# A change to a kernel

A Trainium2 kernel in raw Bass. Each change is traced through the code before it is run; then its result is given, and at the end why.

## The inputs

From the reference program:

~~~python
D_MODEL = 1024
BATCH = 1
SEQ = 512
DEPTH = 1
DEC_BATCH = 8
DEC_SEQ = 16
PAST_LEN = 1024
CHUNK = 64
GLA_BLOCK = 16
EPS = 1e-6
SSD_HEADS = 16
SSD_HEAD_DIM = 64
SSD_INNER = SSD_HEADS * SSD_HEAD_DIM
SSD_GROUPS = 2
SSD_STATE = 128
SSD_CONV = 4
SSD_CONV_DIM = SSD_INNER + 2 * SSD_GROUPS * SSD_STATE
GLA_HEADS = 4
GLA_DK = 128
GLA_DV = 256
GLA_RANK = 16
GLA_TAU = 16.0
ML_HEADS = 4
ML_DK = 256
ML_DV = 256
ML_INNER = ML_HEADS * ML_DV
FFN_HIDDEN = -(-8 * D_MODEL // (3 * 256)) * 256
IN_SPLITS = (SSD_INNER, SSD_CONV_DIM, SSD_HEADS,
             GLA_HEADS * GLA_DK, GLA_HEADS * GLA_DK, GLA_HEADS * GLA_DV,
             GLA_HEADS * GLA_DV, GLA_RANK,
             ML_HEADS * ML_DK, ML_HEADS * ML_DK, ML_INNER,
             ML_HEADS, ML_HEADS, ML_INNER,
             3 * D_MODEL)
IN_DIM = sum(IN_SPLITS)
kernel_name = 'gated_parallel_ssd_gla_mlstm_stream_step'
~~~

The reference program's inputs, by name, type and shape:

~~~text
x_prompt: float32 [1, 512, 1024]
x_sample: float32 [8, 16, 1024]
c_prompt: float32 [1, 1024]
c_sample: float32 [8, 1024]
state_ssd_conv: float32 [1, 8, 3, 1536]
state_ssd: float32 [1, 8, 16, 64, 128]
state_gla: float32 [1, 8, 4, 128, 256]
state_mlstm_c: float32 [1, 8, 4, 256, 256]
state_mlstm_n: float32 [1, 8, 4, 256]
state_mlstm_m: float32 [1, 8, 4]
w_ada: float32 [1, 1024, 6144]
b_ada: float32 [1, 6144]
g_pre_mix: float32 [1, 1024]
g_post_mix: float32 [1, 1024]
g_pre_ffn: float32 [1, 1024]
g_post_ffn: float32 [1, 1024]
w_in: float32 [1, 1024, 12840]
ssd_conv_w: float32 [1, 4, 1536]
ssd_conv_b: float32 [1, 1536]
ssd_dt_bias: float32 [1, 16]
ssd_a_log: float32 [1, 16]
ssd_d: float32 [1, 16]
ssd_norm: float32 [1, 1024]
gla_w_gate: float32 [1, 16, 512]
gla_b_gate: float32 [1, 512]
gla_norm: float32 [1, 1024]
ml_b_i: float32 [1, 4]
ml_b_f: float32 [1, 4]
ml_b_o: float32 [1, 1024]
ml_norm: float32 [1, 1024]
b_branch: float32 [1, 3072]
w_br_ssd: float32 [1, 1024, 1024]
w_br_gla: float32 [1, 1024, 1024]
w_br_ml: float32 [1, 1024, 1024]
w_out: float32 [1, 1024, 1024]
w_ffn_gate: float32 [1, 1024, 2816]
w_ffn_up: float32 [1, 1024, 2816]
w_ffn_down: float32 [1, 2816, 1024]
~~~

## The kernel

This version passes the check below. Parts that the changes do not touch are left out, as marked.

~~~python
from contextlib import ExitStack
import numpy as np
import concourse.bass as bass
from concourse import mybir
F32 = mybir.dt.float32
F32R = mybir.dt.float32r
BF16 = mybir.dt.bfloat16
ALU = mybir.AluOpType
ACT = mybir.ActivationFunctionType
AX = mybir.AxisListType.X
P = 128
D = 1024
KT = D // P
SEQ, DEC_B, DEC_S = 512, 8, 16
T = SEQ + DEC_B * DEC_S
NT = T // P
NPT = SEQ // P
HALF = T // 2
NSTREAM = 1 + DEC_B
# ... lines 20 to 24 left out
FF = 2816
EPS = 1e-6
NEG = -1e30
CB = 512
# ... lines 29 to 104 left out
ADA_FIRST = 2 * D // CB
ADA_ALL = 6 * D // CB
QUADS = 4
# ... lines 108 to 113 left out
def load_modulation(sp, dst, mod, part, sem, sample):
    src = mod[:, part * D:(part + 1) * D]
    src = over(src[1:NSTREAM], 1, DEC_S) if sample else rows_of(src[0], P)
    sp.dma_start(dst, src).then_inc(sem, 16)
# ... lines 118 to 122 left out
        if self.shared is None or name in self.single:
# ... lines 124 to 151 left out
class Projection:
# ... lines 153 to 156 left out
        self.nc, self.m, self.chunks, self.units = nc, m, chunks, order
        self.pt, self.pm, self.gt = pt, pm, gt
        E = m.sem
# ... lines 160 to 162 left out
        self.acc = m.ps("acc", [P, 2, 512])
        self.tm_out = m.sb("tm_out", [P, self.RING, CW])
        self.cm_out = m.sb("cm_out", [P, self.RING, HALF])
        self.hi_done, self.lo_done, self.acc_full = E("hi_done"), E("lo_done"), E("acc_full")
# ... lines 167 to 174 left out
    def tabulate(self):
        U, N = len(self.units), len(self.chunks)
        self.first, self.final = [None] * N, [None] * N
        self.ring, self.nth, self.bank, self.rank = [], [], [], []
# ... lines 179 to 192 left out
        self.slot, self.load_count, counts, std = [], [], [0] * 4, []
        self.splits, self.loads = [[] for _ in range(U)], [[] for _ in range(U)]
        u_out = self.first[self.first_of("out")]
        self.blocks, self.free_at, held, at = {}, {}, [None] * 8, None
        for n, c in enumerate(self.chunks):
# ... lines 198 to 207 left out
            if c.how in ("wino", "down"):
                if at is None:
                    at = 4 * self.slot[std[-2]]
                    held = [self.final[std[-2 if b // 4 == at // 4 else -1]] for b in range(8)]
# ... lines 212 to 252 left out
    def load(self, sp, n):
        s = self.slot[n]
        before = [k for k in range(n) if self.slot[k] == s]
# ... lines 256 to 258 left out
        for d, w, src in self.chunks[n].pieces:
            dst = raw[:, :, d:d + w] if self.chunks[n].how != "down" else \
                raw.rearrange("p (k c) w -> p k (c w)", k=2)[:, d:d + w]
            sp.dma_start(dst, src).then_inc(self.loaded[s], 16)
    def width(self, n):
        return P if self.chunks[n].how == "small" else CW
    def split_hi(self, act, n, q):
# ... lines 266 to 269 left out
        if q == 0:
            act.wait_ge(self.loaded[s], self.load_count[n])
            before = [j for j in range(n) if self.slot[j] == s]
            if before:
                act.wait_ge(self.acc_full, self.final[before[-1]] + 1)
            elif s >= 2:
                act.wait_ge(self.acc_full, self.first[self.first_of("out")])
# ... lines 277 to 297 left out
    def block_hi(self, act, n, q):
        if q == 0:
            act.wait_ge(self.loaded[self.slot[n]], self.load_count[n])
        act.wait_ge(self.acc_full, self.free_at[n, q])
# ... lines 302 to 310 left out
    def out(self, u):
        b = self.bank[u]
        return self.acc[:, b] if b < 2 else self.mx[:, b - 2]
    def unit_out(self, n, x):
        return self.out(self.first[n] + x)[:, 0:HALF]
    def multiply(self, pe, u):
# ... lines 317 to 337 left out
        if c.kind == "CM":
            half, j = (x // 2, x % 2) if c.how == "up" else (x % 2, x // 2)
            tok, col = slice(half * HALF, (half + 1) * HALF), slice(j * P, (j + 1) * P)
# ... lines 341 to 347 left out
        else:
            tok = slice(x * P, (x + 1) * P)
# ... lines 350 to 354 left out
        last.then_inc(self.acc_full, 1)
# ... lines 356 to 362 left out
    def act_unit(self, act, u):
# ... lines 364 to 374 left out
        acc, read = self.out(u), self.read[self.bank[u]]
        if c.how in self.CM:
            out = self.cm_out[:, self.ring[u] % self.RING, :]
            act.wait_ge(self.acc_full, u + 1)
# ... lines 379 to 385 left out
        elif c.how in ("copy_tm", "silu_tm"):
            out = self.tm_out[:, self.ring[u] % self.RING, :]
            act.wait_ge(self.acc_full, u + 1)
# ... lines 389 to 391 left out
            else:
                nc.scalar.activation(out, acc[:, 0:CW], ACT.Tanh, scale=0.5).then_inc(self.tanh_done, 1)
        elif c.how == "small":
            act.wait_ge(self.acc_full, u + 1)
            nc.scalar.activation(self.small_cm[:, x * HALF:(x + 1) * HALF], acc[0:SMALL, 0:HALF], ACT.Copy
                                 ).then_inc(read, 1)
        elif c.how == "conv" and u >= 2:
            act.wait_ge(self.acc_full, u + 1)
            self.conv.take(act, c.dst + x // 2, x % 2, acc, read)
        elif c.how == "out":
            act.wait_ge(self.acc_full, u + 1)
# ... lines 403 to 405 left out
        elif c.how == "up" and x % 2 == 0:
            act.wait_ge(self.acc_full, u + 1)
            self.ffn.gate(act, self.nth[u] // 2, acc[:, 0:HALF], read)
    def act_late(self, act, u):
        how = self.how(u)
        if how == "bias_tm":
            out = self.tm_out[:, self.ring[u] % self.RING, :]
            self.evicted(act, u)
            self.nc.scalar.activation(out, out, ACT.Tanh, scale=0.5).then_inc(self.biased, 1)
# ... lines 415 to 436 left out
    def dve_unit(self, dve, u):
# ... lines 438 to 442 left out
        acc, read = self.out(u), self.read[self.bank[u]]
# ... lines 444 to 447 left out
        elif c.how == "bias_tm":
            out = self.tm_out[:, self.ring[u] % self.RING, :]
            dve.wait_ge(self.acc_full, u + 1)
# ... lines 451 to 455 left out
        elif c.how == "merge":
            self.dve_late(dve, u - 1)
            dve.wait_ge(self.acc_full, u + 1)
            self.merge.add(dve, self.nth[u], acc[:, 0:HALF], read)
        elif c.how == "up" and x % 2 == 1:
            dve.wait_ge(self.acc_full, u + 1)
# ... lines 462 to 483 left out
    def landed(self, eng, kinds, last):
        for kind in kinds:
            stored, hows = (self.tm_stored, self.TM) if kind == "tm" else (self.cm_stored, self.CM)
            total = sum(self.how(u) in hows for u in range(last))
            for r in range(self.RING):
                if total > r:
                    eng.wait_ge(stored[r], 16 * ((total - r + self.RING - 1) // self.RING))
# ... lines 491 to 498 left out
    def take_early(self, act, u):
        n, x = self.units[u]
        act.wait_ge(self.acc_full, u + 1)
# ... lines 502 to 517 left out
class Head(Stage):
# ... lines 519 to 521 left out
        self.nc, self.m, self.mx, self.ident, self.proj, self.conv = nc, m, mx, consts("ident"), proj, conv
# ... lines 523 to 537 left out
        E = self.m.sem
# ... lines 539 to 553 left out
    def act_start(self, act):
        E, nc = self.m.sem, self.nc
# ... lines 556 to 558 left out
        for t in range(NT + 1):
            if t < NT:
                act.wait_ge(E("x_in%d" % t), 16)
                nc.scalar.activation(self.junk[:], self.x[:, t], ACT.Square, accum_out=self.stat[:, t, 0:1])
                act.drain().then_inc(E("squared"), 1)
# ... lines 564 to 572 left out
        for part, k in self.ORDER:
# ... lines 574 to 576 left out
            else:
                at = (slice(None), k, slice(0, HALF) if part == 0 else slice(HALF, SEQ))
                last = nc.scalar.activation(self.hi[at], self.xt[at], ACT.Identity, bias=self.mods[:, 0, k, 0:1],
                                            scale=self.mods[:, 1, k, 0:1])
# ... lines 581 to 584 left out
    def pool_start(self, pool):
        E, nc, stat = self.m.sem, self.nc, self.stat
        nc.gpsimd.memset(self.power[:], -0.5)
        pool.drain()
        for t in range(NT):
            pool.wait_ge(E("squared"), t + 1)
# ... lines 591 to 595 left out
        E, nc = self.m.sem, self.nc
# ... lines 597 to 643 left out
        E, nc = self.m.sem, self.nc
# ... lines 645 to 679 left out
class Convolution(Stage):
# ... lines 681 to 685 left out
        self.nc, self.m, self.ident, self.mx = nc, m, consts("ident"), mx
# ... lines 687 to 698 left out
        E = m.sem
# ... lines 700 to 704 left out
    def load_rows(self, act):
        NH = self.NH
        for r0, r1, src in ((0, NH, 0), (NH, NH + 4, 1), (NH + 4, self.NR, 2)):
            act.dma_start(self.rows[r0:r1, :], self.sources[src]).then_inc(self.rows_in, 16)
        r = 0
        for src in self.br_rows:
            n = src.shape[0] // P
            act.dma_start(self.bias_rows[r:r + n, :], src.rearrange("(c p) -> c p", p=P)).then_inc(self.rows_in, 16)
# ... lines 713 to 745 left out
    def dve(self, dve, step):
# ... lines 747 to 751 left out
        col = self.cols[:, c, :]
# ... lines 753 to 760 left out
        for dst, src in parts:
# ... lines 762 to 817 left out
class Ssd(Stage):
# ... lines 819 to 828 left out
        self.nc, self.m, self.consts, self.masks, self.mx = nc, m, consts, masks, mx
# ... lines 830 to 862 left out
        E = self.m.sem
# ... lines 864 to 873 left out
        E = self.m.sem
        sp.wait_ge(E("y_ready"), i + 1)
        sp.dma_start(self.y_out[i * P:(i + 1) * P, :], self.y[:, i % 2]).then_inc(E("y_out%d" % (i % 2)), 16)
    def load_params(self, sp):
        for k, src in enumerate(self.params):
            sp.dma_start(self.par[:, k, :], rows_of(src, P)).then_inc(self.m.sem("par_in"), 16)
    def sp(self, sp, step):
        E, kind = self.m.sem, step[0]
        if kind == "a" and (step[2] == 0 if step[1] else step[2] == 1):
# ... lines 883 to 887 left out
            sp.dma_start(self.z[:], self.pm[i * P:(i + 1) * P, S_Z:S_Z + D]).then_inc(E("z_in"), 16)
# ... lines 889 to 912 left out
        E, nc = self.m.sem, self.nc
# ... lines 914 to 923 left out
    def act_squares(self, act, gi):
        E, i, g = self.m.sem, gi // 2, gi % 2
# ... lines 926 to 928 left out
        act.drain().then_inc(E("squared"), 1)
    def act(self, act, step):
        E, nc, sm, kind = self.m.sem, self.nc, self.sm, step[0]
        if step == ("prep", 0):
# ... lines 933 to 938 left out
            nc.scalar.activation(self.par[:, 1, :], self.par[:, 1, :], ACT.Copy, scale=-1.0).then_inc(E("par"), 1)
# ... lines 940 to 979 left out
        E, i = self.m.sem, qi // 4
# ... lines 981 to 987 left out
        E = self.m.sem
# ... lines 989 to 998 left out
        E, i, g = self.m.sem, gi // 2, gi % 2
# ... lines 1000 to 1003 left out
        E, i, g = self.m.sem, gi // 2, gi % 2
# ... lines 1005 to 1012 left out
        E, i, g = self.m.sem, gi // 2, gi % 2
# ... lines 1014 to 1018 left out
        E, i, g = self.m.sem, gi // 2, gi % 2
# ... lines 1020 to 1025 left out
        E = self.m.sem
# ... lines 1027 to 1031 left out
    def dve(self, dve, step):
        E, nc, sm, kind = self.m.sem, self.nc, self.sm, step[0]
# ... lines 1034 to 1103 left out
        elif kind == "turn":
            own = lambda ap, a: ap.rearrange("p (c a t) -> p c a t", c=4, a=2)[:, :, a, :]
            tok = slice(self.LAST * P, NT * P)
# ... lines 1107 to 1129 left out
    def pool_root(self, pool, i):
        E, nc, sq = self.m.sem, self.nc, self.sq[:, i % 2]
        pool.wait_ge(E("squared"), 2 * i + 2)
# ... lines 1133 to 1136 left out
        E, kind = self.m.sem, step[0]
# ... lines 1138 to 1142 left out
        E, nc = self.m.sem, self.nc
# ... lines 1144 to 1148 left out
        nc.tensor.matmul(out, self.masks("ident"), over(self.masks("negst" + late), 1, 4), start=True, stop=False)
# ... lines 1150 to 1155 left out
        E, i, g = self.m.sem, gi // 2, gi % 2
# ... lines 1157 to 1167 left out
    def pe(self, pe, step):
        E, nc, sm, kind = self.m.sem, self.nc, self.sm, step[0]
        H, cut, mx = self.H, NPT * self.H, self.mx
# ... lines 1171 to 1187 left out
        elif kind == "a":
            _, i, g = step
            gi, tok = 2 * i + g, slice(i * P, (i + 1) * P)
# ... lines 1191 to 1263 left out
class Gla(Stage):
# ... lines 1265 to 1273 left out
        self.nc, self.m, self.consts, self.mx, self.small_cm = nc, m, consts, mx, small_cm
# ... lines 1275 to 1301 left out
    def out(self, h):
        return self.mx[:, 4 + h // 2, (h % 2) * self.V:(h % 2 + 1) * self.V]
# ... lines 1304 to 1310 left out
        E = self.m.sem
# ... lines 1312 to 1315 left out
    def load(self, sp, i):
        E, s, tok = self.m.sem, i % 2, slice(i * P, (i + 1) * P)
        if i >= 2:
            sp.wait_ge(E("done"), i - 1)
        sp.dma_start(self.qk[:, s].rearrange("p a h t -> p (a h) t"), self.q_rows[:, :, tok]).then_inc(E("in%d" % s), 16)
        sp.dma_start(self.v[:, s], self.pm[tok, S_GV:S_GV + D]).then_inc(E("in%d" % s), 16)
    def load_gr(self, sp, i):
        E, s, tok = self.m.sem, i % 2, slice(i * P, (i + 1) * P)
# ... lines 1324 to 1327 left out
        sp.dma_start(self.gr[:, s], self.pm[tok, S_GR:S_GR + D]).then_inc(E("gr_in%d" % s), 16)
# ... lines 1329 to 1332 left out
        E = self.m.sem
# ... lines 1334 to 1336 left out
        E, kind = self.m.sem, step[0]
# ... lines 1338 to 1372 left out
    def act_squares(self, act, i):
        E = self.m.sem
# ... lines 1375 to 1379 left out
        act.drain().then_inc(E("squared"), 1)
    def act(self, act, step):
        E, nc, kind = self.m.sem, self.nc, step[0]
# ... lines 1383 to 1419 left out
    def pool_root(self, pool, i):
        E, nc, sq = self.m.sem, self.nc, self.sq
        pool.wait_ge(E("squared"), i + 1)
# ... lines 1423 to 1426 left out
        E, nc, kind, W = self.m.sem, self.nc, step[0], self.W
# ... lines 1428 to 1456 left out
        E, nc, n = self.m.sem, self.nc, self.NL[i]
# ... lines 1458 to 1477 left out
        E, nc, n = self.m.sem, self.nc, self.NL[i]
# ... lines 1479 to 1489 left out
        E = self.m.sem
# ... lines 1491 to 1500 left out
    def dve(self, dve, step):
        E, nc, kind, H = self.m.sem, self.nc, step[0], self.H
# ... lines 1503 to 1516 left out
        elif kind == "tile":
            for i, t in self.active(step):
                n = self.NL[i]
                if t == 0:
# ... lines 1521 to 1523 left out
                    nc.vector.tensor_tensor(self.att[:, i % 2], self.heads(self.mx[:, 0, :]),
                                            over(self.consts("ident"), 1, H), ALU.mult).then_inc(E("diag_read"), 1)
# ... lines 1526 to 1562 left out
        E, nc, kind, H, V = self.m.sem, self.nc, step[0], self.H, self.V
# ... lines 1564 to 1590 left out
    def pe_tile(self, pe, i, t):
        E, nc, n, H = self.m.sem, self.nc, self.NL[i], self.H
        qk, v, ident = self.qk[:, i % 2], self.v[:, i % 2], self.consts("ident")
# ... lines 1594 to 1648 left out
class Mlstm(Stage):
# ... lines 1650 to 1652 left out
    G, F, MI, WI, EM, WT, DC, DEN, REC = range(9)
# ... lines 1654 to 1662 left out
        self.nc, self.m, self.consts, self.masks, self.mx, self.small_tm = nc, m, consts, masks, mx, small_tm
# ... lines 1664 to 1690 left out
        E = self.m.sem
# ... lines 1692 to 1696 left out
    def load(self, sp, i):
        E, s, tok = self.m.sem, i % 2, slice(i * P, (i + 1) * P)
        sp.dma_start(self.qk[:, s].rearrange("p a h t -> p (a h) t"), self.q_rows[:, :, tok]).then_inc(E("in%d" % s), 16)
        sp.dma_start(self.ve[:, s, :, 0:self.V], self.pm[tok, S_MV:S_MV + D].rearrange("t (h v) -> t h v", h=self.H)
                     ).then_inc(E("in%d" % s), 16)
    def load_so(self, sp, i):
        E = self.m.sem
# ... lines 1704 to 1707 left out
        sp.dma_start(self.so[:], self.pm[i * P:(i + 1) * P, S_MO:S_MO + D]).then_inc(E("so_in"), 16)
# ... lines 1709 to 1716 left out
        E = self.m.sem
# ... lines 1718 to 1720 left out
        E, kind, H = self.m.sem, step[0], self.H
# ... lines 1722 to 1770 left out
    def act_squares(self, act, i):
        E = self.m.sem
# ... lines 1773 to 1775 left out
        for h in range(self.H):
            self.nc.scalar.activation(self.junk[:, h], self.y[:, h * self.V:(h + 1) * self.V], ACT.Square,
                                      scale=self.sm[:, i % 2, self.REC, h:h + 1], accum_out=self.sq[:, 0, h:h + 1])
        act.drain().then_inc(E("squared"), 1)
    def act(self, act, step):
        E, nc, kind, H = self.m.sem, self.nc, step[0], self.H
# ... lines 1782 to 1790 left out
        elif kind == "wts":
# ... lines 1792 to 1806 left out
            for b in range(2):
# ... lines 1808 to 1810 left out
                nc.scalar.activation(self.k_tm[:, 2 * b:2 * b + 2, :], self.mx[:, 3 + b, :].rearrange(
                    "p (h k) -> p h k", h=2), ACT.Copy, scale=self.K_SCALE).then_inc(E("k_tm"), 1)
# ... lines 1813 to 1843 left out
    def pool_root(self, pool, i):
        E, nc, sq = self.m.sem, self.nc, self.sq
        pool.wait_ge(E("squared"), i + 1)
# ... lines 1847 to 1858 left out
        E, nc, sm = self.m.sem, self.nc, self.sm[:, i % 2]
# ... lines 1860 to 1874 left out
        E = self.m.sem
# ... lines 1876 to 1885 left out
        E, nc, kind, H = self.m.sem, self.nc, step[0], self.H
# ... lines 1887 to 2001 left out
        self.nc.tensor.matmul(out, self.masks("ident"), over(self.masks(mask + late), 1, self.H), start=True, stop=False)
        for h in range(self.H):
            last = self.nc.tensor.matmul(out[:, h * P:(h + 1) * P], over(k[:, h], 1, P), self.consts("ident"),
                                         start=False, stop=(h == self.H - 1))
        return last
    def pe(self, pe, step):
        E, nc, kind, H, mx = self.m.sem, self.nc, step[0], self.H, self.mx
        ident = self.consts("ident")
# ... lines 2010 to 2145 left out
class AdaRest(Stage):
    NG = (ADA_ALL - ADA_FIRST) // QUADS
# ... lines 2148 to 2150 left out
        self.mx, self.ident, self.mod_cols, self.g_cols = mx, consts("ident"), mod_cols, g_cols
        self.nc, self.m, self.c_t, self.mod, self.acc = nc, m, c_t, mod, mx[:, 5, :]
# ... lines 2153 to 2159 left out
    def over(self, eng):
        eng.wait_ge(self.stored, 16 * QUADS * self.NG)
# ... lines 2162 to 2168 left out
    def sp(self, sp, step):
# ... lines 2170 to 2182 left out
        if n + 1 == self.NG * KT:
            sp.wait_ge(self.row_done, self.NG)
            for g in range(self.NG):
                for j in range(QUADS):
                    c = (ADA_FIRST + g * QUADS + j) * CB
                    sp.dma_start(self.mod[:, c:c + CB], self.rows[j * 32:j * 32 + NSTREAM, g, :]).then_inc(self.stored, 16)
# ... lines 2189 to 2193 left out
    def pe(self, pe, step):
        if step[0] == "cols":
            pe.wait_ge(self.row_done, self.NG)
# ... lines 2197 to 2211 left out
    def dve(self, dve, step):
# ... lines 2213 to 2221 left out
        if n % KT == KT - 1:
            g = n // KT
            dve.wait_ge(self.b_in, 16 * QUADS * self.NG)
# ... lines 2225 to 2234 left out
        self.nc, self.m, self.mx, self.ident = nc, m, mx, consts("ident")
        self.small_cm, self.small_tm, self.last_unit, self.proj = small_cm, small_tm, last_unit, proj
# ... lines 2237 to 2254 left out
class Merge(Stage):
# ... lines 2256 to 2258 left out
        self.nc, self.m, self.mx, self.ident = nc, m, mx, consts("ident")
        self.ys, self.gt, self.norm_cols, self.proj, self.first = ys, gt, norm_cols, proj, first
# ... lines 2261 to 2264 left out
        proj.raw_x = m.sb("raw_x", [P, 2, KT, CW])
# ... lines 2266 to 2273 left out
        E = self.m.sem
# ... lines 2275 to 2279 left out
        E = self.m.sem
# ... lines 2281 to 2295 left out
        E = self.m.sem
# ... lines 2297 to 2305 left out
    def free(self, eng, i):
        if i == 1:
            eng.wait_ge(self.proj.acc_full, self.first)
        if i == 2:
            eng.wait_ge(self.proj.acc_full, self.unit_of(1, 0))
    def act(self, act, step):
        E = self.m.sem
# ... lines 2313 to 2316 left out
        for k in range(KT):
            last = self.nc.scalar.activation(self.yt[i][0][:, k, t * P:(t + 1) * P],
                                             self.mx[:, 2 * (n % 2) + k // 4, (k % 4) * P:(k % 4 + 1) * P], ACT.Copy,
                                             scale=self.norm_cols[:, i * KT + k:i * KT + k + 1])
        last.then_inc(E("yt_hi"), 1)
    def dve(self, dve, step):
        E = self.m.sem
# ... lines 2324 to 2340 left out
        E, nc = self.m.sem, self.nc
# ... lines 2342 to 2353 left out
    def split(self, nth):
        c = nth % 16
        at = (slice(None), c // 2, slice((c % 2) * HALF, (c % 2 + 1) * HALF))
        return self.acts[0][at], self.acts[1][at], self.merged[at]
    def split_hi(self, act, nth):
        E = self.m.sem
        hi, _, src = self.split(nth)
        act.wait_ge(E("summed"), nth - 16 + 1)
        act.wait_ge(self.proj.acc_full, self.unit_of(2, 0))
        self.nc.scalar.activation(hi, src, ACT.Copy).then_inc(E("m_hi"), 1)
    def split_lo(self, dve, nth):
        E = self.m.sem
        hi, lo, src = self.split(nth)
        dve.wait_ge(E("m_hi"), nth - 32 + 1)
        self.nc.vector.tensor_tensor(lo, src, hi.bitcast(F32), ALU.subtract).then_inc(E("m_lo"), 1)
class Norm(Stage):
    STEPS = [(k, t) for t in range(NT) for k in ("root", "sum", "scale", "turn")]
    def __init__(self, nc, m, consts, mx, mod, g_post, x_rows, mod_cols, acts, proj, x1_rows):
        self.x1_rows = x1_rows
        self.nc, self.m, self.mx, self.ident = nc, m, mx, consts("ident")
        self.mod, self.g_post, self.x_rows, self.mod_cols, self.acts, self.proj = mod, g_post, x_rows, mod_cols, acts, proj
        self.mix, self.res = m.sb("mix", [P, 2, D]), m.sb("res", [P, D])
        m.sb("rest", [P, 2, D])
        with ExitStack() as after:
            own = Ctx(nc, after, "")
            self.f1, self.temps = own.sb("ff_f1", [P, 2, 2, T], F32R), own.sb("ff_temps", [P, 8, HALF])
        self.yf = m.sb("yf", [P, KT, T])
        self.h, self.junk = m.sb("h", [P, D]), m.sb("junk", [P, D])
# ... lines 2382 to 2385 left out
        self.gate, self.g_rows = m.sb("gate", [P, 2, D]), m.sb("g_rows", [P, D])
# ... lines 2387 to 2394 left out
        E = self.m.sem
# ... lines 2396 to 2399 left out
        E, (kind, t) = self.m.sem, step
# ... lines 2401 to 2418 left out
    def act(self, act, step):
        E, nc, (kind, t) = self.m.sem, self.nc, step
        if kind == "root":
            act.drain()
            nc.scalar.activation(self.junk[:], self.mix[:, t % 2], ACT.Square, accum_out=self.stat[:, t, 0:1])
            act.drain().then_inc(E("squared"), 1)
        elif kind == "sum":
            act.wait_ge(E("x1"), t + 1)
            nc.scalar.activation(self.junk[:], self.mix[:, t % 2], ACT.Square, accum_out=self.stat[:, t, 3:4])
            act.drain().then_inc(E("squared"), 1)
# ... lines 2429 to 2435 left out
    def pool(self, pool, step):
        E, nc, (kind, t) = self.m.sem, self.nc, step
# ... lines 2438 to 2441 left out
        if kind in ("root", "sum"):
            a, eps = (0, 4 * EPS) if kind == "root" else (3, EPS)
            pool.wait_ge(E("squared"), 2 * t + (kind == "sum") + 1)
            nc.gpsimd.tensor_scalar(self.stat[:, t, a + 1:a + 2], self.stat[:, t, a:a + 1], 1.0 / D, eps, ALU.mult, ALU.add)
# ... lines 2446 to 2448 left out
    def dve(self, dve, step):
        E, nc, (kind, t) = self.m.sem, self.nc, step
        if kind == "sum":
# ... lines 2452 to 2458 left out
            nc.vector.scalar_tensor_tensor(mix, mix, self.stat[:, t, 2:3], self.gate[:, 0 if t < NPT else 1], ALU.mult,
# ... lines 2460 to 2463 left out
        elif kind == "scale":
# ... lines 2465 to 2468 left out
        elif kind == "turn":
            n = 1 if t < NPT else DEC_B
            s = slice(0, 1) if t < NPT else slice(1, NSTREAM)
# ... lines 2472 to 2481 left out
            for q in range(2):
                at = (slice(None), slice(4 * q, 4 * q + 4), slice(t * P, (t + 1) * P))
# ... lines 2484 to 2486 left out
    def pe(self, pe, step):
        E, nc, (kind, t) = self.m.sem, self.nc, step
# ... lines 2489 to 2491 left out
        for q in range(2):
            if t >= 2:
                pe.wait_ge(E("tr_read"), 2 * (t - 2) + q + 1)
            for k in range(4):
                last = nc.tensor.transpose(self.mx[:, 2 * (t % 2) + q, k * P:(k + 1) * P],
                                           self.h[:, (4 * q + k) * P:(4 * q + k + 1) * P], self.ident)
# ... lines 2498 to 2500 left out
class Ffn(Stage):
    NG = FF // P
    STEPS = [("turned", k) for k in range(5)] + [("start", 0), ("rows", 0), ("x1", 0)] + [("last", t) for t in range(NT)]
    FIRST = 3
    P1, U, V, W, G0, G1, F0, F1 = range(8)
    HELD = 3
    def __init__(self, nc, m, norm, mod, g_post, y_rows, proj):
        self.nc, self.m, self.norm, self.mod, self.g_post, self.y_rows, self.proj = nc, m, norm, mod, g_post, y_rows, proj
        proj.read += [m.sem("read%d" % b) for b in range(2, 8)]
        self.t_hi, self.t_lo = m.sb("t_hi", [P, 4, 4, HALF], F32R), m.sb("t_lo", [P, 4, 4, HALF], F32R)
        self.total = m.sb("total", [P, NT, D])
        self.fs, self.s1, self.temps = (proj.f0, norm.f1), proj.s1, norm.temps
        self.sg, self.f = norm.sg, proj.mo_bias[:, 0:2 * HALF].rearrange("p (s t) -> p s t", s=2)
        spare = [c for c in proj.chunks if c.how == "down"][-2]
        self.spare = proj.chunks.index(spare)
        self.gate_rows = proj.raw[:, proj.slot[self.spare]].rearrange("p (v k) c -> p v (k c)", v=2)
        self.gp = norm.h
        raw = proj.raw[:, 1 - proj.slot[self.spare]].rearrange("p (v k) c -> p v (k c)", v=2)
        yf, temps = norm.yf[:].rearrange("p k t -> p (k t)"), self.temps[:].rearrange("p a c -> p (a c)")
        self.x1 = [yf[:, 0:D], yf[:, D:2 * D], raw[:, 0], raw[:, 1], temps[:, 8 * HALF - D:]]
    def over(self, eng):
        pass
    def sp(self, sp, step):
        if step[0] == "start":
            self.sp_start(sp)
        elif step[0] == "x1":
            self.norm.x1_stored(sp, NT)
            sp.wait_ge(self.proj.acc_full, self.proj.first[self.spare + 1] + 1)
            for t in range(NT):
                sp.dma_start(self.x1[t], self.norm.x1_rows[t * P:(t + 1) * P, :]).then_inc(self.m.sem("x1_in%d" % t), 16)
# ... lines 2531 to 2533 left out
        E = self.m.sem
# ... lines 2535 to 2539 left out
        E = self.m.sem
# ... lines 2541 to 2549 left out
    def product(self, k, n, x):
        return self.f[:, k % 2] if self.proj.chunks[n].how == "up" else self.temps[:, self.F1 if x // 2 else self.F0]
    def split_hi(self, act, k, n, x):
        E = self.m.sem
# ... lines 2554 to 2557 left out
        if j >= 4:
            act.wait_ge(E("down"), 10 * (j // 2 - 1))
        self.nc.scalar.activation(self.place(0, n, x), self.product(k, n, x), ACT.Copy).then_inc(E("f_hi"), 1)
    def split_lo(self, dve, k, n, x):
        E = self.m.sem
# ... lines 2563 to 2565 left out
    def sum(self, dve, n, q):
        E, nc, proj = self.m.sem, self.nc, self.proj
        X = lambda i, l: proj.quarter(n, i, l)
        if q == 0:
            dve.wait_ge(proj.loaded[proj.slot[n]], proj.load_count[n])
# ... lines 2571 to 2583 left out
    def multiply_quarter(self, pe, n, x, out, acc_full):
        nc, (hi, lo) = self.nc, self.norm.acts
        whi, wlo = self.proj.block(self.proj.hi, n, x), self.proj.block(self.proj.lo, n, x)
        second = slice(HALF, 2 * HALF)
        if x in (1, 0, 5):
            ks, tok = (slice(4, 8), slice(0, HALF)) if x == 0 else (slice(0, 4), slice(0, HALF)) if x == 1 else \
                (slice(4, 8), second)
            ahi, alo = hi[:, ks, tok], lo[:, ks, tok]
# ... lines 2592 to 2595 left out
        for k in range(4):
            nc.tensor.matmul(out, wlo[:, k], ahi[:, k], start=(k == 0), stop=False)
            nc.tensor.matmul(out, whi[:, k], alo[:, k], start=False, stop=False)
            last = nc.tensor.matmul(out, whi[:, k], ahi[:, k], start=False, stop=(k == 3))
        last.then_inc(acc_full, 1)
    def act_quarter(self, act, u, n, x, acc, read):
        E, nc, w = self.m.sem, self.nc, self.proj.chunks[n].dst - self.FIRST
        if x == 1:
# ... lines 2604 to 2607 left out
            act.wait_ge(self.proj.acc_full, u + 1)
            nc.scalar.activation(self.temps[:, self.P1], acc, ACT.Copy)
            act.drain().then_inc(read, 1)
        elif x in (3, 6):
            half = x // 4
            act.wait_ge(E("quarter"), 3 * w + (3 if half else 1))
            g = self.temps[:, self.G0 + half]
            nc.scalar.activation(g, g, ACT.Silu)
            act.drain().then_inc(E("silu"), 1)
    def dve_quarter(self, dve, u, n, x, acc, read):
        E, nc, proj, w = self.m.sem, self.nc, self.proj, self.proj.chunks[n].dst - self.FIRST
        bank, free = lambda q: proj.unit_out(n, q), lambda q: proj.read[WINO_BANK[q]]
        add = lambda out, a, b: nc.vector.tensor_tensor(self.temps[:, out], a, self.temps[:, b], ALU.add)
# ... lines 2621 to 2624 left out
        elif x == 4:
            dve.wait_ge(proj.acc_full, u + 1)
            add(self.U, bank(4), self.P1).then_inc(free(4), 1)
            dve.drain().then_inc(E("quarter"), 1)
            add(self.W, bank(2), self.U)
            dve.drain()
        elif x == 5:
            dve.wait_ge(proj.acc_full, u + 1)
            add(self.G1, bank(5), self.W).then_inc(free(5), 1)
            dve.drain().then_inc(E("quarter"), 1)
        elif x == 6:
            dve.wait_ge(proj.acc_full, u + 1)
            add(self.V, bank(6), self.U).then_inc(free(6), 1)
            dve.drain()
            add(self.F0, bank(3), self.V).then_inc(free(3), 1)
            add(self.F1, bank(2), self.V).then_inc(free(2), 1)
            dve.drain()
            for half in range(2):
                dve.wait_ge(E("silu"), 2 * (w + self.FIRST) + half + 1)
                f = self.temps[:, self.F0 + half]
                nc.vector.tensor_tensor(f, f, self.temps[:, self.G0 + half], ALU.mult)
                dve.drain().then_inc(E("product"), 1)
    def multiply(self, pe, nth, n, x, out, acc_full):
        E, nc = self.m.sem, self.nc
        i, t, c = nth // 10, x // 2, x % 2
# ... lines 2650 to 2665 stand in the diff
        part = self.total[:, x // 2, (x % 2) * CB:(x % 2 + 1) * CB]
        if x < self.HELD and not final:
            return
        dve.wait_ge(self.proj.acc_full, u + 1)
        if x < self.HELD:
            nc.vector.tensor_copy(part, acc).then_inc(read, 1)
        elif nth < 10:
            nc.vector.tensor_copy(part, acc).then_inc(read, 1)
        else:
            nc.vector.tensor_tensor(part, part, acc, ALU.add).then_inc(read, 1)
        if x == 9:
            dve.drain().then_inc(E("down"), 10)
        if final:
            dve.drain().then_inc(E("tile"), 1)
            if x % 2 == 1:
                self.gated(dve, x // 2)
    def pe(self, pe, step):
        pass
    def sp_start(self, sp):
        E = self.m.sem
        sp.wait_ge(self.proj.lo_done, self.proj.index[self.spare, 1] + 1)
        sp.dma_start(self.gp[:], rows_of(self.g_post, P)).then_inc(E("gate_in"), 16)
        for v in range(2):
            load_modulation(sp, self.gate_rows[:, v, :], self.mod, 5, E("gate_in"), v == 1)
    def dve_start(self, dve):
        dve.wait_ge(self.m.sem("gate_in"), 48)
        for v in range(2):
            self.nc.vector.tensor_tensor(self.gate_rows[:, v], self.gate_rows[:, v], self.gp[:], ALU.mult)
        dve.drain()
    T_PARTS = ((0, 0), (0, 1), (1, 1), (1, 0))
    def t_part(self, k):
        l, half = self.T_PARTS[k]
        return self.norm.yf[:, 4 * l:4 * l + 4, half * HALF:(half + 1) * HALF]
    def act_turned(self, act, k):
        E = self.m.sem
        if k == 4:
            return
        act.wait_ge(self.proj.acc_full, self.proj.first[self.proj.first_of("up")])
        act.wait_ge(E("t"), k + 1)
        self.nc.scalar.activation(self.t_hi[:, k], self.t_part(k), ACT.Copy).then_inc(E("t_hi"), 1)
    def dve_turned(self, dve, k):
        E, part = self.m.sem, self.t_part
        if k == 0:
            dve.wait_ge(self.norm.m.sem("hi"), 2 * NT)
        if k < 4:
            a, b = ((1, 0), (2, 1), (2, 0), (3, 2))[k]
            dve.drain()
            self.nc.vector.tensor_tensor(part(k), part(a), part(b), ALU.subtract).then_inc(E("t"), 1)
        if k:
            dve.wait_ge(E("t_hi"), k)
            self.nc.vector.tensor_tensor(self.t_lo[:, k - 1], part(k - 1), self.t_hi[:, k - 1].bitcast(F32), ALU.subtract
                                         ).then_inc(E("t_lo"), 1)
    def act(self, act, step):
        if step[0] == "turned":
            return self.act_turned(act, step[1])
        if step[0] != "last":
            return
        t = step[1]
# ... lines 2724 to 2731 stand in the diff
        if step[0] != "last":
            return
        t = step[1]
        E, nc, stat = self.m.sem, self.nc, self.norm.stat
        pool.wait_ge(E("squared"), 2 * t + 1)
        nc.gpsimd.tensor_scalar(stat[:, t, 3:4], stat[:, t, 0:1], 1.0, EPS, ALU.mult, ALU.add)
        pool.drain()
        pool.wait_ge(E("squared"), 2 * t + 2)
        nc.gpsimd.tensor_tensor(stat[:, t, 4:5], stat[:, t, 3:4], stat[:, t, 1:2], ALU.add)
        pool.drain()
        nc.gpsimd.tensor_tensor(stat[:, t, 2:3], stat[:, t, 4:5], self.norm.power[:], ALU.pow).then_inc(E("root"), 1)
    def dve(self, dve, step):
        t = step[1]
        E, nc, y = self.m.sem, self.nc, self.total[:, t]
        if step[0] == "turned":
            return self.dve_turned(dve, t)
        if step[0] == "rows":
            return self.dve_start(dve)
        if step[0] != "last":
            return
        dve.wait_ge(E("root"), t + 1)
        dve.wait_ge(E("x1_in%d" % t), 16)
        for c in range(2):
            col = slice(c * CB, (c + 1) * CB)
            nc.vector.scalar_tensor_tensor(y[:, col], self.slot(t)[:, col], self.norm.stat[:, t, 2:3],
                                           self.x1[t][:, col], ALU.mult, ALU.add).then_inc(E("y"), 1)
    def slot(self, t):
        return self.norm.junk[:] if t % 2 else self.gp[:]
    def gated(self, dve, t):
        if t >= 2:
            dve.wait_ge(self.m.sem("y"), 2 * (t - 1))
        self.nc.vector.tensor_tensor(self.slot(t), self.total[:, t], self.gate_rows[:, 0 if t < NPT else 1], ALU.mult)
        dve.drain()
    def sp_tile(self, sp, t):
        E = self.m.sem
        for c in range(2):
            col = slice(c * CB, (c + 1) * CB)
            sp.wait_ge(E("y"), 2 * t + c + 1)
            sp.dma_start(self.y_rows(t)[:, col], self.total[:, t, col]).then_inc(E("stored"), 16)
def spread(plan, stage, steps, units, apart=None):
    done = 0
    for n, u in enumerate(units):
        plan.append((None, u))
        upto = (n + 1) * len(steps) // len(units)
# ... lines 2776 to 2781 left out
def lead(plan, stage, units):
    for n, u in enumerate(units):
        plan.append((None, u))
        if n == len(units) - 3:
            plan.append((stage, "early"))
def layer(nc, products, consts, masks, act_hi, act_lo, proj, a, outs, c_t, mod, scratch, shared, x_rows, y_rows):
# ... lines 2788 to 2790 left out
    mx = products.enter_context(nc.psum_tensor("mx", [P, 6, 512], F32))
# ... lines 2792 to 2803 left out
    with ExitStack() as keep:
# ... lines 2805 to 2808 left out
        x_tm, b_tm, bc_cm = k.sb("x_tm", [P, NT, D]), k.sb("b_tm", [P, NT, 2 * SSD_N]), k.sb("bc_cm", [P, 4, T])
# ... lines 2810 to 2836 left out
    with ExitStack() as own:
        area(own, "no_").sb("yt", [P, 2, KT, T])
        norm = Norm(nc, area(own, "no_", last), consts, mx, mod, a["g_post_mix"][0], x_rows, mod_cols, (act_hi, act_lo),
                    proj, ys[0])
    with ExitStack() as own:
        ffn = Ffn(nc, area(own, "ff_", last, ("stored",)), norm, mod, a["g_post_ffn"][0], y_rows, proj)
# ... lines 2843 to 2847 left out
    ssd.PREV, gla.PREV, mlstm.PREV, merge.PREV, norm.PREV = (conv, ada, small), (ssd,), (gla,), (mlstm,), (merge,)
    proj.mo_bias_in = sems.sem("mo_bias")
    proj.head, proj.conv, proj.merge, proj.norm, proj.ffn, proj.mx = head, conv, merge, norm, ffn, mx
    plan = [(ada, "early")]
    for u in range(u_z):
        plan.append((None, u))
        n, x = proj.units[u]
# ... lines 2855 to 2879 left out
    for u in range(u_out, len(proj.units)):
        plan.append((None, u))
        v = u - u_out - 3
        plan += [(norm, s) for k, s in enumerate(norm.STEPS) if v == 4 * (k // 4) + k % 4]
        v = u - len(proj.units) + 10
# ... lines 2885 to 2887 left out
    assert [u for s, u in plan if s is None] == list(range(len(proj.units)))
    for stage in (conv, ada, small, ssd, gla, mlstm, merge, norm, ffn):
        assert [x for s, x in plan if s is stage and x != "early"] == list(stage.STEPS), stage
    early_starts = [s for s, x in plan if x == "early"]
    def enter(eng, stage):
        stage.begin(eng)
        if stage in (mlstm, norm):
# ... lines 2895 to 2907 left out
    with nc.Block() as block:
# ... lines 2909 to 2927 left out
        def _(pool):
            head.pool_start(pool)
            for stage, x in plan:
# ... lines 2931 to 2933 left out
                elif stage is not None:
# ... lines 2935 to 2939 left out
                    if stage is norm and x == stage.STEPS[0]:
# ... lines 2941 to 2956 left out
        def _(sp):
            head.sp_start(sp)
            for stage, x in plan:
# ... lines 2960 to 2964 left out
                else:
# ... lines 2966 to 2972 left out
                    if stage is merge and x == merge.STEPS[NT]:
                        norm.load_gates(sp)
# ... lines 2975 to 2978 left out
def projection_chunks(a):
# ... lines 2980 to 2983 left out
    chunks.insert(4, Chunk("CM", "small", [(0, RANK, cols(w, C_GLR, RANK)), (RANK, SSD_H, cols(w, C_DT, SSD_H)),
                                        (RANK + SSD_H, 8, cols(w, C_MI, 8))], units=2))
    for kind, how, col, dst, count in (("TM", "silu_tm", C_Z, S_Z, 4), ("CM", "copy_cm", C_GQ, R_GQ, 4),
# ... lines 2987 to 2989 left out
        chunks += [Chunk(kind, how, [(0, CW, cols(w, col + n * CW))], dst + n * CW) for n in range(count)]
# ... lines 2991 to 2998 left out
    def up(j):
        at["up", j] = len(chunks)
        chunks.append(Chunk("CM", "up" if j < Ffn.FIRST else "wino",
                            [(k * P, P, cols(a[name][0], j * P, P)) for k, name in enumerate(("w_ffn_gate", "w_ffn_up"))], j,
                            units=4 if j < Ffn.FIRST else 7))
    def down(i):
        rows = a["w_ffn_down"][0][2 * i * P:2 * (i + 1) * P, :].rearrange("(k p) n -> p k n", p=P)
        chunks.append(Chunk("TM", "down", [(0, 2, rows)], i, units=10))
# ... lines 3007 to 3010 left out
    for j in range(2, pairs):
        up(j)
        order += [(at["up", j], x) for x in range(7 if j >= Ffn.FIRST else 4)]
        if j % 2 == 0 and j < pairs - 2:
            order += down(j // 2 - 1)
    order += down(pairs // 2 - 2) + down(pairs // 2 - 1)
    return chunks, order
def build(nc, a, outs):
    with ExitStack() as stack:
        g = Ctx(nc, stack, "")
        scratch = lambda name, shape: nc.dram_tensor(name, shape, F32, kind="Internal").ap()
        mod = scratch("mod", [NSTREAM, 6 * D])
        pt, pm, gt = scratch("pt", [R_ALL, T]), scratch("pm", [T, S_ALL]), scratch("gt", [3 * D, T])
        ys = scratch("ys", [3, T, D])
# ... lines 3025 to 3032 left out
        def x_rows(t):
            return a["x_prompt"][0, t * P:(t + 1) * P, :] if t < NPT else \
                a["x_sample"].rearrange("b s d -> (b s) d")
        def y_rows(t):
            return outs[0][0, t * P:(t + 1) * P, :] if t < NPT else outs[1].rearrange("b s d -> (b s) d")
# ... lines 3038 to 3046 left out
        proj = Projection(nc, m, chunks, order, pt, pm, gt)
        branch = lambda c: [n for n in range(3) if c is chunks[proj.first_of("merge") + 4 * n + c.dst // CW]][0]
        proj.acts = lambda c: proj.merge.yt[branch(c)] if c.how == "merge" else own
        small_cm, small_tm = m.sb("small_cm", [SMALL, T]), m.sb("small_tm", [P, NT, SMALL])
        proj.mo_bias = m.sb("mo_bias", [P, D])
        proj.br_bias, norm_cols = m.sb("br_bias", [P, 3 * KT]), m.sb("norm_cols", [P, 3 * KT])
        g_cols, mod_cols = m.sb("g_cols", [P, KT]), m.sb("mod_cols", [P, 2, KT, NSTREAM])
        pre_cols, mods = m.sb("pre_cols", [P, KT]), m.sb("mods", [P, 2, KT, NSTREAM])
        proj.small_cm, proj.f0, proj.s1 = small_cm, f0, s1
# ... lines 3056 to 3078 left out
~~~

## The check

Each version is built for the chip and then run in the instruction-level simulator with its race detector on. The run must end, and the outputs must be finite and agree with the reference within bounds. A version can fail by a data race, a semaphore race, a deadlock, NaN or inf, wrong values, a read of memory that it has not written, or a refusal by the build. The simulator fills memory that was never written with NaN and refuses most reads of bytes that still belong to an earlier tile.

## Change 1, to the kernel above

~~~diff
--- before.py
+++ after.py
@@ -2650,16 +2650,33 @@
         pe.wait_ge(E("f_lo"), 4 * (i + 1))
         tok, col = slice(t * P, (t + 1) * P), slice(c * CB, (c + 1) * CB)
         f = self.fs[i % 2]
+        begun = self.begun(i, x)
+        if begun:
+            pe.wait_ge(E("down"), 10 * i)
+            nc.tensor.matmul(out, self.norm.ident, self.total[:, t, col], start=True, stop=False)
         for k in range(2):
             whi, wlo = (self.proj.block(part, n, k)[:, col] for part in (self.proj.hi, self.proj.lo))
             held = x < self.HELD
-            nc.tensor.matmul(out, f[:, 0, k, tok], wlo, start=(k == 0 and not (held and i)), stop=False)
+            nc.tensor.matmul(out, f[:, 0, k, tok], wlo, start=(k == 0 and not (held and i) and not begun), stop=False)
             nc.tensor.matmul(out, f[:, 1, k, tok], whi, start=False, stop=False)
             last = nc.tensor.matmul(out, f[:, 0, k, tok], whi, start=False,
                                     stop=(k == 1 and (not held or i == self.NG // 2 - 1)))
         last.then_inc(acc_full, 1)
+    def begun(self, i, x):
+        return i == self.NG // 2 - 1 and x >= 6
+    def last_acc(self, x):
+        u = len(self.proj.units) - 10 + x
+        return u, self.proj.out(u)
     def add(self, dve, u, nth, x, acc, read):
         E, nc = self.m.sem, self.nc
+        if self.begun(nth // 10, x):
+            t, col = x // 2, slice((x % 2) * CB, (x % 2 + 1) * CB)
+            dve.wait_ge(E("y"), 2 * (t - 1))
+            dve.wait_ge(self.proj.acc_full, u + 1)
+            nc.vector.tensor_tensor(self.slot(t)[:, col], acc, self.gate_rows[:, 0 if t < NPT else 1, col], ALU.mult)
+            if x % 2 == 1:
+                dve.drain()
+            return
         if nth == 0:
             self.norm.x1_stored(dve, NT)
         final = nth >= self.NG // 2 * 10 - 10
@@ -2724,8 +2741,13 @@
         E, nc, stat = self.m.sem, self.nc, self.norm.stat
         for c in range(2):
             col = slice(c * CB, (c + 1) * CB)
-            act.wait_ge(E("tile"), 2 * t + c + 1)
-            nc.scalar.activation(self.temps[:].rearrange("p a c -> p (a c)")[:, col], self.total[:, t, col], ACT.Square, scale=D ** -0.5,
+            if t < 3:
+                act.wait_ge(E("tile"), 2 * t + c + 1)
+                src = self.total[:, t, col]
+            else:
+                u, src = self.last_acc(2 * t + c)
+                act.wait_ge(self.proj.acc_full, u + 1)
+            nc.scalar.activation(self.temps[:].rearrange("p a c -> p (a c)")[:, col], src, ACT.Square, scale=D ** -0.5,
                                  accum_out=stat[:, t, c:c + 1])
             act.drain().then_inc(E("squared"), 1)
     def pool(self, pool, step):
~~~

### Trace

**Step 1. The hunks.**
- Hunk 1a, `Ffn.multiply`: for `i == 10` (`NG = 22`, `NG // 2 - 1 = 10`) and `x >= 6`, adds a PE wait `down >= 100` and an identity matmul of `total[:, t, col]` into `out` with `start=True`. The first product matmul then loses `start`.
- Hunk 1b: new helpers `begun` and `last_acc`, the latter giving unit `len(units) - 10 + x` and its PSUM bank.
- Hunk 1c, `Ffn.add`: for those four units, DVE waits on `y` and `acc_full`, then writes `slot(t)[:, col] = acc * gate_rows`. The early return skips the add into `total`, the `read` increment, `tile`, `down` and `gated`.
- Hunk 2, `Ffn.act` "last": for `t >= 3`, the Square reads the PSUM bank after a wait on `acc_full`. Before, it read `total` after a wait on `tile`.

**Step 2. Indices.** There are 11 down chunks of 10 units, so `nth` runs 0..109. The order ends with `down(pairs // 2 - 2) + down(pairs // 2 - 1)`, so the last ten units are chunk `i = 10`, and `last_acc(x)` names the unit with `nth = 100 + x`. The begun units are x = 6, 7 (t = 3) and x = 8, 9 (t = 4). ACT uses `2 * t + c` = 6..9 for t = 3, 4. The two sets agree.

**Step 3. Seed matmul, ordering on `total`.** Has DVE finished adding chunk 9 into `total[:, 3:5]` when PE reads it? At `x == 9` the line `dve.drain().then_inc(E("down"), 10)` fires once per chunk. After chunks 0..9 the value is 100, which is the PE wait. The drain covers all earlier adds, so this side is closed.

The later overwrite of `total[:, t]` by the "last" `scalar_tensor_tensor` follows DVE's own wait `acc_full >= u + 1` for that tile's units. That increment sits on the unit's last matmul. The Trainium skill, "TensorE: Matmul & The Clock Gate", states that matmuls start and end in program order, so the seed read is complete by then.

**Step 4. Seed matmul, operands and flags.** `ident` and `total` are both in SBUF. `total` is fp32, and `ident` already serves as a matmul operand in `Mlstm`. The output is `[128, 512]` fp32, one bank. HELD is 3, so x ≥ 6 is never held.

The seed carries `start=True`, and the six following matmuls carry `start=False`. The last has `stop=True`, since `not held` is true. The bank ends with the old total plus the new product, the sum DVE used to form. `total[:, 3:5]` was first written at `nth < 10` by `tensor_copy`, so no unwritten bytes are read.

**Step 5. Removed increments.**
- `down` now stops at 100. The printed waiter `act.wait_ge(E("down"), 10 * (j // 2 - 1))` with j ≤ 21 asks for at most 90, so it is met.
- `tile` now reaches 6 (x = 0..5). ACT waits on it only for t < 3, at most `2*2 + 1 + 1 = 6`, which is met.
- `read` is no longer raised for x = 6..9. The bank table and the PE wait on `read` are in lines left out. If any of these four units reused another's bank, PE would lack its release. That cannot be settled from the printed lines.

**Step 6. The new `y` wait.** For t = 3 DVE waits `y >= 4`, and for t = 4 it waits `y >= 6`. These are the values `gated` used, but they now come one unit earlier, at x = 6 and x = 8 instead of 7 and 9. DVE itself raises `y` in the "last" steps.

If step ("last", 1) stood after unit x = 6 in the plan, DVE would wait on itself. The placement after `v = u - len(proj.units) + 10` is left out. A hang is therefore possible only through unseen lines.

The guard on `slot(3) = junk` and `slot(4) = gp` keeps its meaning: tile t − 2 has been consumed before the slot is rewritten.

**Step 7. `slot(t)` write, then read.** Both halves are written at x = 2t and x = 2t + 1. The odd unit ends with `dve.drain()`, ahead of the "last" read of `self.slot(t)[:, col]`. This same-engine read-after-write is closed by that drain. The instruction takes one PSUM input (`acc`) and one SBUF input, and writes fp32 to SBUF, which is legal.

**Step 8. Who reads the bank of unit x = 6?** Let u = `len(units) - 4`. Two readers now exist.
- DVE: `dve.wait_ge(self.proj.acc_full, u + 1)`, then `tensor_tensor(self.slot(t)[:, col], acc, ...)`, with `acc = self.out(u)` from `dve_unit`.
- ACT: `act.wait_ge(self.proj.acc_full, u + 1)`, then `activation(..., src, ACT.Square)`, with `src = self.proj.out(u)`.

Both read the same bank on all 128 partitions. Is there an edge between them?

DVE before ACT: the begun branch raises no semaphore. There is no `read`, no `tile`, and the drain carries no increment. ACT's only wait for t ≥ 3 is `acc_full`, and its earlier waits stop at `tile >= 6`, raised at x = 5, before this read. No edge runs in this direction.

ACT before DVE: DVE waits `y >= 4` and `acc_full`. `y >= 4` follows from `root >= 2`, which follows from `squared >= 4`, the squares of tile 1. The square of x = 6 raises `squared` to 7, and DVE learns of that only through `root >= 4` in ("last", 3). That step comes after its own reads of x = 6 and 7, because it consumes `slot(3)`. No edge runs in this direction either.

The two reads are released by the same increment and are unordered.

**Step 9. Is read against read a fault?** The Trainium skill, "PSUM — Partial Sum Buffer", states that two engines on one bank and quadrant at once raise a collision error. It includes a ScalarE read paired with a VectorE read, and says colliding readers can get wrong data. Guarding has to be by bank and quadrant, through semaphores.

In the passing code ACT read `total` in SBUF, and DVE was the only reader of these banks. The change adds a second engine with nothing ordering it.

The same pair exists for x = 7, 8 and 9. At x = 8 DVE waits `y >= 6`, which rests on `squared >= 6` only, while ACT's read of that bank raises `squared` to 9.

**Step 10. Remaining chain.** `squared` still rises twice per tile to 10, matching Pool's waits `2t + 1` and `2t + 2`. `root` and `y` are unchanged, and `sp_tile` stores `total` after `y`. The sum of squares comes from the full fp32 total in PSUM, so the values agree if the reads are clean. No memory is added.

**Step 11. Forecast.** Counts, flags and values hold on the printed lines. The hang candidates of steps 5 and 6 rest on lines left out. The missing order between ACT's Square and DVE's multiply on the banks of units x = 6..9 holds on every schedule, and it is first met at x = 6. The expected failure is a PSUM bank conflict reported as a data race.

Verdict before the run: it fails with a data race (chance of passing: 22 in 100).

### Result

The version failed with a data race.

~~~text
PsumBankConflict: PSUM bank conflict (core 0): DVE READ(mx) and the earlier Activation READ(mx) both use PSUM bank 3, partitions 0-31, and nothing orders them: the earlier instruction is Activation instruction #1445 and engine DVE is only synchronized with Activation instructions through #1442.
Prior Instruction I-3319 : ACT Activation wait:S[pj_acc_full]>=542 out=[dt.float32@ff_temps_set:[[2560, 128], [1, 512]], dt.float32@no_stat_set+18:[[30, 128], [1, 1]]] in=[dt.float32@mx_set+512:[[3072, 128], [1, 512]], 0, 0.03125, 0] func=ActivationFunctionType.Square 
Current Instruction I-7264 : DVE TensorTensor wait:S[pj_acc_full]>=542 out=[dt.float32@no_junk_set:[[1024, 128], [1, 512]]] in=[dt.float32@mx_set+512:[[3072, 128], [1, 512]], dt.float32@pj_raw_set:[[4096, 128], [1, 512]]] op=AluOpType.mult 
~~~

## Trying a fix

Step 8 found this. DVE I-7264 and ACT Square I-3319 read PSUM bank 3 after `pj_acc_full >= 542`; DVE knows Activation only through #1442, not #1445. `squared >= x + 1` before DVE's read supplies the missing edge for all four units and keeps ACT's direct PSUM read.

~~~diff
--- before.py
+++ after.py
@@ -2673,4 +2673,5 @@
             t, col = x // 2, slice((x % 2) * CB, (x % 2 + 1) * CB)
             dve.wait_ge(E("y"), 2 * (t - 1))
+            dve.wait_ge(E("squared"), x + 1)
             dve.wait_ge(self.proj.acc_full, u + 1)
             nc.vector.tensor_tensor(self.slot(t)[:, col], acc, self.gate_rows[:, 0 if t < NPT else 1, col], ALU.mult)
~~~

For x = 6..9 the counts are 7..10, each raised by the drain behind that unit's Square, so ACT's read ends before DVE's begins. ACT needs only `tile >= 6`, raised at x = 5, and `acc_full`, so the printed lines give no wait cycle. Later increments follow the counted ones on ACT. The remaining risk is the left-out plan and bank table: `y >= 6` at x = 8, or a missing `read`. Chance of passing: 85 in 100.

The patched version passed the check.

The run confirms that the wait on `squared` cures the fault: in the simulator no unordered bank reads remain, and the kernel ends with correct values (the patched version was not run on a chip). It gives up the overlap of DVE's multiply with ACT's Square of the same unit, and keeps the seed matmul and ACT's PSUM read. The `acc_full` wait before DVE's read is now implied by the new one.

## Why change 1 failed

The deciding rule is in the Trainium skill, "PSUM — Partial Sum Buffer": two engines may not touch one bank and quadrant at once, a ScalarE read against a VectorE read included. In the passing kernel ACT squared `total` in SBUF behind the `tile` wait, so the printed lines gave this result one PSUM reader.

By the same page the result on a chip would be harmed if the reads overlap, with a collision error and mostly wrong data; they can overlap, since nothing orders one after the other (not run).

The trace in hindsight. Step 8 decided it, and step 9 supplied the read-against-read rule; both hold.

Steps 5 and 6 rested on left-out lines: the bank table, PE's wait on `read`, and the plan position of the "last" steps. The bound j ≤ 21 in step 5 also rests on them, since `j` is defined there. The patched version keeps the missing `read` increments, the earlier `y` wait and the seed matmul, and it ends with correct values, so those doubts close for the simulator.

The message reports only the pair at x = 6, so the unordered pairs at x = 7, 8 and 9 in the failing version rest on the code alone.

To carry over. When a change lets two engines access one PSUM bank in the same quadrant, a read against a read included, check that semaphores order the two accesses, directly or through other engines. A shared wait on the matmul's completion orders each reader after PE, not after the other.
